# A change to a kernel

A Trainium2 kernel in raw Bass. Each change is traced through the code before it is run; then its result is given, and at the end why.

## The inputs

From the reference program:

~~~python
D_MODEL = 1024
BATCH = 1
SEQ = 256
DEPTH = 2
RMS_EPS = 1e-6
CHUNK = 128
A_HEADS = 4
A_HEAD_DIM = D_MODEL // 8
A_WIDTH = A_HEADS * A_HEAD_DIM
B_GROUP = 16
B_WIDTH = D_MODEL // 2
B_GROUPS = B_WIDTH // B_GROUP
B_STATE = 64
DT_MIN = 1e-3
DT_MAX = 1e-1
AB_IN = 2 * A_WIDTH + B_WIDTH
AB_OUT = A_WIDTH + B_WIDTH
C_HEADS = 8
QK_NOPE = 128
QK_ROPE = 64
V_HEAD = 128
Q_LORA = 384
KV_LORA = 256
C_IN = Q_LORA + KV_LORA + QK_ROPE
ROPE_THETA = 10000.0
Q_BLOCK = 128
D_FF = 2816
N_EXPERTS = 8
TOP_K = 2
D_FF_EXPERT = 3584
MOE_BLOCK = 128
kernel_name = "hybrid_sgu_s5_mla_moe_encoder"
~~~

The reference program's inputs, by name, type and shape:

~~~text
x: float32 [1, 256, 1024]
c: float32 [1, 1024]
ada_w: float32 [2, 1024, 6144]
ada_b: float32 [2, 6144]
norm_mix_g: float32 [2, 1024]
norm_ffn_g: float32 [2, 1024]
final_g: float32 [1024]
ab_w_in: float32 [1, 1024, 1536]
sgu_v_g: float32 [1, 4, 128]
sgu_w_s: float32 [1, 4, 128, 128]
sgu_b_s: float32 [1, 4, 128]
s5_lam_re: float32 [1, 2, 32, 64]
s5_lam_im: float32 [1, 2, 32, 64]
s5_log_dt: float32 [1, 2, 32]
s5_b_re: float32 [1, 2, 32, 64, 16]
s5_b_im: float32 [1, 2, 32, 64, 16]
s5_c_re: float32 [1, 2, 32, 16, 64]
s5_c_im: float32 [1, 2, 32, 16, 64]
s5_d: float32 [1, 512]
s5_w_glu: float32 [1, 512, 512]
ab_w_out: float32 [1, 1024, 1024]
ffn_w1: float32 [1, 1024, 2816]
ffn_w3: float32 [1, 1024, 2816]
ffn_w2: float32 [1, 2816, 1024]
mla_w_in: float32 [1, 1024, 704]
mla_q_norm_g: float32 [1, 384]
mla_kv_norm_g: float32 [1, 256]
mla_w_uq: float32 [1, 384, 1536]
mla_w_ukv: float32 [1, 256, 2048]
mla_w_o: float32 [1, 1024, 1024]
moe_w_router: float32 [1, 1024, 8]
moe_w1: float32 [1, 8, 1024, 3584]
moe_w3: float32 [1, 8, 1024, 3584]
moe_w2: float32 [1, 8, 3584, 1024]
~~~

## The kernel

This version passes the check below. Parts that the changes do not touch are left out, as marked.

~~~python
import concourse.bass as bass
from concourse import mybir
from contextlib import ExitStack
F32 = mybir.dt.float32
I32 = mybir.dt.int32
ALU = mybir.AluOpType
ACT = mybir.ActivationFunctionType
AX = mybir.AxisListType
P = 128
D, T = 1024, 256
KD, TT = D // P, T // P
EPS = 1e-6
HEADS_A = 4
STATE, GROUPS = 64, 32
QUADS = 4
S5_TILES = 32
BATCHES = S5_TILES // 2
F_DENSE = 2816 // P
HEADS, QT, KVT = 8, 3, 2
SCALE = (128 + 64) ** -0.5
E_N = 8
F_CHUNKS = 3584 // 512
SPILL = 3
BLOCKS = E_N + SPILL
SLOTS, ITEM = 7, 4096
TWO_PI = 6.283185307179586
ROUND = 12582912.0
OFF = 4096.0
SIZES = ([8 * 512] * 4 + [8 * 512] * 3 + [8 * 512] * 20 + [4 * 512] + [8 * 512] * 2
# ... lines 30 to 32 left out
I_MOE = 55
MOE_ITEMS = 3 * F_CHUNKS
COLS = {}
def _cols(table, spec):
    at = 0
    for name, n in spec:
        table[name] = (at, at + n)
        at += n
    return at
N_KEEP = _cols(COLS, [("c", 8), ("ada_b", 96), ("g_mix", 16), ("g_ffn", 16), ("g_fin", 8), ("g_sgu", 4),
                      ("d_skip", 4), ("g_q", 3), ("g_kv", 2), ("half_pi", 1), ("ident", P), ("step", 8), ("down", 8)])
COLS_A = {}
N_A = _cols(COLS_A, [("c_re", S5_TILES * 32), ("c_im", S5_TILES * 32),
                     ("lam_re", 32), ("lam_im", 32), ("log_dt", 32), ("w_s", 512), ("b_s", 512), ("iota", T)])
COLS_C = {}
N_C = _cols(COLS_C, [("cos", T), ("sin", T), ("rot", P)])
COLS_D = {}
N_D = _cols(COLS_D, [("router", 64), ("iota_s", P), ("tri", P)])
def trunk(nc, x_in, keep_in, a_in, b_in, c_in, d_in, pre_in, moe_in, out, upto=4):
    ctx = ExitStack()
    with ctx:
        def sb(name, shape, dt=F32):
            return ctx.enter_context(nc.sbuf_tensor(name, shape, dt))
        def sem(name):
            return ctx.enter_context(nc.semaphore(name))
# ... lines 58 to 63 left out
        cs = sb("cs", [P, KD])
        cs_rows = sb("cs_rows", [P, KD, 32])
        mod = sb("mod", [P, 96])
        gain = sb("gain", [P, 4, KD])
        var = sb("var", [P, T])
        rstd = sb("rstd", [P, T])
        ARENA = 17040
        arena = sb("arena", [P, ARENA])
        psum = ctx.enter_context(nc.psum_tensor("psum", [P, 8, 512], F32))
        bank = [psum[:, i, :] for i in range(8)]
        def kp(name):
            a, b = COLS[name]
            return keep[:, a:b]
        ident = kp("ident")
        class Phase:
            def __init__(self):
                self.at = 0
            def cut(self, *shape):
                n = 1
                for s in shape:
                    n *= s
                v = arena[:, self.at:self.at + n]
                self.at += n
                assert self.at <= ARENA, self.at
                if len(shape) == 2:
                    v = v.rearrange("p (a b) -> p a b", a=shape[0])
                if len(shape) == 3:
                    v = v.rearrange("p (a b c) -> p a b c", a=shape[0], b=shape[1])
                return v
        ph = Phase()
        pa = ph.cut(N_A)
        def ka(name):
            a, b = COLS_A[name]
            return pa[:, a:b]
        c_re = ka("c_re").rearrange("p (a b) -> p a b", a=32)
        c_im = ka("c_im").rearrange("p (a b) -> p a b", a=32)
        w_s = ka("w_s").rearrange("p (a b) -> p a b", a=4)
        b_s = ka("b_s").rearrange("p (a b) -> p a b", a=4)
        iota_t = ka("iota")
        ua = ph.cut(4, T)
        va = ph.cut(TT, 512)
        ub = ph.cut(4, T)
        ub_rev = ph.cut(4, T)
        small = ph.cut(12, 32)
        dt, mag, th, whole_th, s1, c1, fr, fi, tmp_a, tmp_b, den, tmp_c = (small[:, i, :] for i in range(12))
        vstat = ph.cut(8)
        tab_s = ph.cut(2, 2, T)
        tab_c = ph.cut(2, 2, T)
        turn = ph.cut(2, 2, T)
        whole = ph.cut(2, T)
        part = ph.cut(2, T)
        xre = ph.cut(2, 2, T)
        xim = ph.cut(2, 2, T)
        row = ph.cut(2, P)
        b_mat = ph.cut(2, 8, P)
        ab = h
        t1, t2, zr, zi = (sq[:, 2 * i:2 * i + 2, :] for i in range(4))
        s_tmp = sq[:, 0:2, :]
        ph = Phase()
        silu_f = ph.cut(4, T)
        act_f = ph.cut(4, T)
        ph = Phase()
        pc = ph.cut(N_C)
        cos_t, sin_t, rot = (pc[:, COLS_C[n][0]:COLS_C[n][1]] for n in ("cos", "sin", "rot"))
        z = ph.cut(6, T)
        var2 = ph.cut(2, T)
        rstd2 = ph.cut(2, T)
        k_rope = ph.cut(T)
        qn = ph.cut(HEADS, T)
        qr = ph.cut(4, T)
        kn = ph.cut(HEADS, T)
        vv = ph.cut(TT, D)
        rope_tmp = ph.cut(4, T)
        probs = ph.cut(2, TT, T)
        probs_t = ph.cut(2, TT, T)
        rmax = ph.cut(2, 2)
        rsum = ph.cut(2, 2)
        rinv = ph.cut(2, 2)
        att = h
        ph = Phase()
        pd = ph.cut(N_D)
        router = pd[:, 0:64].rearrange("p (k e) -> p k e", k=KD)
        iota_s, tri = (pd[:, COLS_D[n][0]:COLS_D[n][1]] for n in ("iota_s", "tri"))
        h_tok = ph.cut(TT, D)
        pick = ph.cut(BLOCKS, TT, P)
        spread = ph.cut(BLOCKS, T)
        g_pick = ph.cut(TT, P)
        hg = ph.cut(KD, P)
        silu_e = ph.cut(2, 512)
        act_e = ph.cut(2, 512)
        act_t = ph.cut(2, 512)
        ye = ph.cut(D)
        y_moe = ph.cut(KD, T)
        rt = ph.cut(24, TT, E_N)
        logit, is1, key, one1, rest, is2, one2, taken, pos, gate, gsel, cnt, over, rank, r_tmp = (
            rt[:, i] for i in range(15))
        top = ph.cut(8, TT)
        gates = ph.cut(6, TT)
        spill_at = ph.cut(SPILL, TT)
        spill_gate = ph.cut(SPILL, TT)
        spill_info = ph.cut(8)
        spill_int = ctx.enter_context(nc.sbuf_tensor("spill_int", [1, 8], I32))
        x_in_s, keep_s, pa_s, pc_s, pd_s = (sem(n) for n in ("x_loaded", "keep_loaded", "a_loaded", "c_loaded", "d_loaded"))
        item_in = [sem(f"item_in{i}") for i in range(SLOTS)]
        items_used = sem("items_used")
        act_own, dve_own, pool_own = sem("act_own"), sem("dve_own"), sem("pool_own")
        cs_ready, ones_ready = sem("cs_ready"), sem("ones_ready")
        sq_ready, ss_ready, var_ready, rstd_ready, xn_ready, h_act, h_dve = (
            sem(n) for n in ("sq_ready", "ss_ready", "var_ready", "rstd_ready", "xn_ready", "h_act", "h_dve"))
        row_ready, row_copied = sem("row_ready"), sem("row_copied")
        col_ready, col_used, mod_ready = sem("col_ready"), sem("col_used"), sem("mod_ready")
        b_loaded = [sem("b_loaded0"), sem("b_loaded1")]
        uvb_ready, uvb_act = sem("uvb_ready"), sem("uvb_act")
        rev_ready = sem("rev_ready")
        vvar_ready, vstd_ready, v_ready = sem("vvar_ready"), sem("vstd_ready"), sem("v_ready")
        s_ready, s_used = sem("s_ready"), sem("s_used")
        exps_ready, angle_ready, sc1_ready = sem("exps_ready"), sem("angle_ready"), sem("sc1_ready")
        turn_ready, tab_ready = sem("turn_ready"), sem("tab_ready")
        cmat_ready = sem("cmat_ready")
        vw_ready, vw_used, xs_ready, c_done, yq_ready, tab_used = (
            sem(n) for n in ("vw_ready", "vw_used", "xs_ready", "c_done", "yq_ready", "tab_used"))
        gelu_ready, glu_ready, sig_ready, ab_ready = (sem(n) for n in ("gelu_ready", "glu_ready", "sig_ready", "ab_ready"))
        proj_ready, x_updated = sem("proj_ready"), sem("x_updated")
        up_ready, silu_ready, actf_ready, down_done = (sem(n) for n in ("up_ready", "silu_ready", "actf_ready", "down_done"))
        z_ready, z_act, zsq_ready, zss_ready, zvar_ready, zstd_ready, lat_ready = (
            sem(n) for n in ("z_ready", "z_act", "zsq_ready", "zss_ready", "zvar_ready", "zstd_ready", "lat_ready"))
        rk_done, rq_done, qk_mm, qk_act, qk_dve, rope_ready = (
            sem(n) for n in ("rk_done", "rq_done", "qk_mm", "qk_act", "qk_dve", "rope_ready"))
        score_ready, max_ready, exp_ready, probs_ready, pt_mm, pt_ready, o_mm, o_ready = (
            sem(n) for n in ("score_ready", "max_ready", "exp_ready", "probs_ready", "pt_mm", "pt_ready", "o_mm", "o_ready"))
        logit_mm, taken_ready, pos_mm, gexp_ready, gdiff_ready, pick_ready, g_ready, spread_mm, spread_ready = (
            sem(n) for n in ("logit_mm", "taken_ready", "pos_mm", "gexp_ready", "gdiff_ready", "pick_ready", "g_ready",
                             "spread_mm", "spread_ready"))
        tok_mm, tok_act, tok_dve, spill_ready = sem("tok_mm"), sem("tok_act"), sem("tok_dve"), sem("spill_ready")
        hg_mm, hg_act, hg_dve = sem("hg_mm"), sem("hg_act"), sem("hg_dve")
        eup, esilu, eact, etr, etr_copied, ydone, ye_act, ye_dve, sc_mm, y_added = (
            sem(n) for n in ("eup", "esilu", "eact", "etr", "etr_copied", "ydone", "ye_act", "ye_dve", "sc_mm", "y_added"))
        moe_done = sem("moe_done")
        stored = sem("stored")
        block = ctx.enter_context(nc.Block())
        ADA_OF = [(4 + 2 * b, 2) if b < 4 else (8 + b, 1) for b in range(BATCHES)]
        SS_BANK = [2, 4, 0, 6, 0]
        N_NORM = {1: 1, 2: 2, 3: 3, 4: 4}[upto]
        def job_out(job):
            if job < 4:
                return qn[:, 2 * job:2 * job + 2, :]
            if job < 6:
                return qr[:, 2 * (job - 4):2 * (job - 4) + 2, :]
            if job < 10:
                return kn[:, 2 * (job - 6):2 * (job - 6) + 2, :]
            return vv[:, (job - 10) // 2, ((job - 10) % 2) * 512:((job - 10) % 2) * 512 + 512]
        def pick_at(b, i):
            flat = pick.rearrange("p a b c -> p (a b c)")
            return flat[:, bass.ds(b * (TT * P) + i * P, P)]
        def spread_at(b):
            flat = spread.rearrange("p a b -> p (a b)")
            return flat[:, bass.ds(b * T, T)]
        @block.sync
        def _(eng):
            eng.dma_start(keep[:, :], keep_in).then_inc(keep_s, 16)
            eng.dma_start(x[:, :, :], x_in).then_inc(x_in_s, 16)
            limit = [0, 30, 48, 55, 55][upto]
            for i in range(limit):
                if i >= SLOTS:
                    eng.wait_ge(items_used, i - SLOTS + 1)
                n = SIZES[i]
                eng.dma_start(ring[:, i % SLOTS, 0:n], pre_in[i, :, 0:n]).then_inc(item_in[i % SLOTS], 16)
                if i == 3:
                    eng.dma_start(pa, a_in).then_inc(pa_s, 16)
            if upto == 4:
                def expert_items(e, b):
                    for m in range(MOE_ITEMS):
                        i = I_MOE + m
                        eng.wait_ge(items_used, b * MOE_ITEMS + (i - SLOTS + 1))
                        eng.dma_start(ring[:, i % SLOTS, :], moe_in[e, m]).then_inc(item_in[i % SLOTS], 16)
                expert_items(0, 0)
                with eng.Fori(1, E_N) as b:
                    expert_items(b, b)
                eng.wait_ge(spill_ready, 1)
                more = eng.value_load(spill_int[0:1, 0:1], min_val=0, max_val=SPILL)
                with eng.If(more > 0):
                    with eng.Fori(0, more) as j:
                        e = eng.value_load(spill_int[0:1, bass.ds(j + 1, 1)], min_val=0, max_val=E_N - 1)
                        expert_items(e, j + E_N)
            eng.wait_ge(h_dve, N_NORM + 1)
            eng.dma_start(out, h[:, :, :]).then_inc(stored, 16)
            eng.wait_ge(stored, 16)
        @block.gpsimd
        def _(eng):
            own = [0]
            def link(ins):
                own[0] += 1
                ins.then_inc(pool_own, 1)
                eng.wait_ge(pool_own, own[0])
            eng.dma_start(b_mat[:, 0], b_in[0]).then_inc(b_loaded[0], 16)
            eng.wait_ge(pa_s, 16)
            eng.wait_ge(angle_ready, 1)
            for b in range(BATCHES):
                q, dr, jp = b // 4, (b // 2) % 2, b % 2
                n = b // 2 + 1
                if b % 2 == 0 and n < BATCHES // 2:
                    if n >= 2:
                        eng.wait_ge(vw_ready, 2 * (n - 1))
                    eng.dma_start(b_mat[:, n % 2], b_in[n]).then_inc(b_loaded[n % 2], 16)
                tiles = [dr * 16 + q * 4 + 2 * jp + i for i in range(2)]
                for i, t in enumerate(tiles):
                    ins = eng.tensor_scalar(part[:, i, :], iota_t, th[:, t:t + 1], None, ALU.mult)
                link(ins)
                link(eng.tensor_scalar(whole, part, ROUND, ROUND, ALU.add, ALU.subtract))
                if b >= 2:
                    eng.wait_ge(tab_ready, b - 1)
                eng.tensor_tensor(turn[:, b % 2], part, whole, ALU.subtract).then_inc(turn_ready, 1)
                eng.wait_ge(turn_ready, b + 1)
            if upto >= 3:
                eng.wait_ge(x_updated, 2 * KD)
                eng.dma_start(pc, c_in).then_inc(pc_s, 16)
            if upto == 4:
                eng.wait_ge(x_updated, 3 * KD)
                eng.dma_start(pd, d_in).then_inc(pd_s, 16)
        @block.scalar
        def _(eng):
            own = [0]
            def link(ins):
                own[0] += 1
                ins.then_inc(act_own, 1)
                eng.wait_ge(act_own, own[0])
            def copy_row(a):
                eng.wait_ge(row_ready, a + 1)
                if a >= 2:
                    eng.wait_ge(col_ready, a - 1)
                eng.activation(row[:, a % 2, :], bank[a % 2][:, 0:P], ACT.Copy).then_inc(row_copied, 1)
            def norm(n, final=False):
                if n == 0:
                    eng.wait_ge(x_in_s, 16)
                else:
                    eng.wait_ge(x_updated, KD * n)
                eng.activation(sq[:, :, :], x[:, :, :], ACT.Square).then_inc(sq_ready, 1)
                if n == 0:
                    return
                norm_root(n)
                norm_apply(n, final)
            def norm_root(n):
                eng.wait_ge(var_ready, n + 1)
                eng.activation(rstd[:, :], var[:, :], ACT.Sqrt).then_inc(rstd_ready, 1)
            def norm_apply(n, final=False):
                if final:
                    return
                eng.wait_ge(xn_ready, n + 1)
                eng.wait_ge(mod_ready, 1 + (n > 0))
                sh = (n // 2) * 48 + (n % 2) * 24
                for k in range(0, KD, 2):
                    ins = eng.activation(h[:, k, :], sq[:, k, :], ACT.Identity, bias=mod[:, sh + k:sh + k + 1],
                                         scale=gain[:, n, k:k + 1])
                ins.then_inc(h_act, 1)
            eng.wait_ge(keep_s, 16)
            link(eng.activation(cs[:, :], kp("c"), ACT.Silu))
            eng.activation(cs_rows[:, :, :], cs[:, :].unsqueeze(2).to_broadcast([P, KD, 32]), ACT.Copy).then_inc(cs_ready, 1)
            norm(0)
            for a in range(4):
                copy_row(a)
            norm_root(0)
            norm_apply(0)
            eng.wait_ge(pa_s, 16)
            link(eng.activation(dt, ka("log_dt"), ACT.Exp))
            eng.wait_ge(sc1_ready, 1)
            eng.activation(mag, tmp_a, ACT.Exp).then_inc(exps_ready, 1)
            eng.wait_ge(angle_ready, 1)
            eng.activation(s1, th, ACT.Sin, scale=TWO_PI)
            link(eng.activation(tmp_b, th, ACT.Abs))
            eng.activation(c1, tmp_b, ACT.Sin, bias=kp("half_pi"), scale=-TWO_PI).then_inc(exps_ready, 1)
            def tables(b):
                eng.wait_ge(turn_ready, b + 1)
                if b >= 2:
                    eng.wait_ge(tab_used, b - 1)
                link(eng.activation(tab_s[:, b % 2], turn[:, b % 2], ACT.Sin, scale=TWO_PI))
                link(eng.activation(turn[:, b % 2], turn[:, b % 2], ACT.Abs))
                eng.activation(tab_c[:, b % 2], turn[:, b % 2], ACT.Sin, bias=kp("half_pi"), scale=-TWO_PI)\
                    .then_inc(tab_ready, 1)
            for i in range(2):
                eng.wait_ge(uvb_ready, i + 1)
                eng.activation(ub[:, 2 * i:2 * i + 2, :], bank[6 + i].rearrange("p (a b) -> p a b", a=2), ACT.Copy)\
# ... lines 345 to 355 left out
            eng.activation(vstat, vstat, ACT.Sqrt).then_inc(vstd_ready, 1)
            for b in range(BATCHES):
                for i in range(ADA_OF[b][1]):
                    copy_row(ADA_OF[b][0] + i)
                if b + 2 < BATCHES:
                    tables(b + 2)
            eng.wait_ge(yq_ready, QUADS)
# ... lines 363 to 375 left out
            if upto >= 3:
# ... lines 377 to 384 left out
                for job in range(0, 14, 2):
                    eng.wait_ge(qk_mm, job + 1)
                    eng.activation(job_out(job), bank[job % 4][:, :] if job >= 10 else
                                   bank[job % 4][:, :].rearrange("p (a b) -> p a b", a=2), ACT.Copy).then_inc(qk_act, 1)
                for hd in range(HEADS + 1):
# ... lines 390 to 420 left out
                    def silu(c):
                        eng.wait_ge(eup, b * F_CHUNKS + c + 1)
                        if c >= 2:
                            eng.wait_ge(eact, b * F_CHUNKS + c - 1)
                        eng.activation(silu_e[:, c % 2, :], bank[2 * (c % 2)][:, :], ACT.Silu).then_inc(esilu, 1)
# ... lines 426 to 436 left out
        def _(eng):
            own = [0]
            def link(ins):
                own[0] += 1
                ins.then_inc(dve_own, 1)
                eng.wait_ge(dve_own, own[0])
            def norm(n, final=False):
                eng.wait_ge(ss_ready, n + 1)
                link(eng.tensor_scalar(var[:, :], bank[SS_BANK[n]][:, 0:T], 1.0 / D, EPS, ALU.mult, ALU.add))
                eng.reciprocal(var[:, :], var[:, :]).then_inc(var_ready, 1)
                if n == 0:
                    return
                norm_apply(n, final)
            def norm_apply(n, final=False):
                eng.wait_ge(rstd_ready, n + 1)
                eng.tensor_tensor(sq[:, :, :], x[:, :, :], rstd[:, :].unsqueeze(1).to_broadcast([P, KD, T]), ALU.mult)\
                    .then_inc(xn_ready, 1)
                eng.wait_ge(xn_ready, n + 1)
                if final:
                    for k in range(KD):
                        ins = eng.tensor_scalar(h[:, k, :], sq[:, k, :], kp("g_fin")[:, k:k + 1], None, ALU.mult)
                else:
                    sh = (n // 2) * 48 + (n % 2) * 24
                    for k in range(1, KD, 2):
                        ins = eng.tensor_scalar(h[:, k, :], sq[:, k, :], gain[:, n, k:k + 1], mod[:, sh + k:sh + k + 1],
                                                ALU.mult, ALU.add)
                ins.then_inc(h_dve, 1)
            def make_gain(n):
                sc = (n // 2) * 48 + (n % 2) * 24 + 8
                g = kp("g_mix" if n % 2 == 0 else "g_ffn")[:, (n // 2) * 8:(n // 2) * 8 + 8]
                return eng.scalar_tensor_tensor(gain[:, n, :], mod[:, sc:sc + 8], 1.0, g, ALU.add, ALU.mult)
            def residual(count, gate_at, base_bank, ready, done):
                for m in range(KD):
                    eng.wait_ge(ready, done(m))
                    eng.scalar_tensor_tensor(x[:, m, :], bank[base_bank + m // 2][:, (m % 2) * T:(m % 2) * T + T],
                                             mod[:, gate_at + m:gate_at + m + 1], x[:, m, :], ALU.mult, ALU.add)\
                        .then_inc(x_updated, 1)
            def take_columns(a):
                eng.wait_ge(col_ready, a + 1)
                eng.tensor_tensor(mod[:, 4 * a:4 * a + 4], bank[a % 2][:, P:2 * P:32], kp("ada_b")[:, 4 * a:4 * a + 4],
                                  ALU.add).then_inc(col_used, 1)
                eng.wait_ge(col_used, a + 1)
            eng.memset(ones[:, :], 1.0).then_inc(ones_ready, 1)
            eng.wait_ge(keep_s, 16)
            norm(0)
            for a in range(4):
                take_columns(a)
            link(make_gain(0))
            eng.sem_inc(mod_ready, 1)
            norm_apply(0)
            eng.wait_ge(pa_s, 16)
            eng.wait_ge(act_own, 2)
            eng.tensor_tensor(tmp_a, ka("lam_re"), dt, ALU.mult).then_inc(sc1_ready, 1)
            link(eng.tensor_tensor(th, ka("lam_im"), dt, ALU.mult))
            link(eng.tensor_scalar(th, th, 1.0 / TWO_PI, None, ALU.mult))
            link(eng.tensor_scalar(whole_th, th, ROUND, ROUND, ALU.add, ALU.subtract))
            eng.tensor_tensor(th, th, whole_th, ALU.subtract).then_inc(angle_ready, 1)
            def output_matrices():
                eng.wait_ge(exps_ready, 2)
                link(eng.tensor_tensor(s1, s1, mag, ALU.mult))
                link(eng.tensor_tensor(c1, c1, mag, ALU.mult))
                link(eng.tensor_scalar(c1, c1, 1.0, None, ALU.subtract))
                lr, li = ka("lam_re"), ka("lam_im")
                link(eng.tensor_tensor(tmp_a, lr, lr, ALU.mult))
                link(eng.tensor_tensor(tmp_b, li, li, ALU.mult))
                link(eng.tensor_tensor(den, tmp_a, tmp_b, ALU.add))
                link(eng.reciprocal(den, den))
                link(eng.tensor_tensor(tmp_a, c1, lr, ALU.mult))
                link(eng.tensor_tensor(tmp_b, s1, li, ALU.mult))
                link(eng.tensor_tensor(tmp_a, tmp_a, tmp_b, ALU.add))
                link(eng.tensor_tensor(fr, tmp_a, den, ALU.mult))
                link(eng.tensor_tensor(tmp_a, s1, lr, ALU.mult))
                link(eng.tensor_tensor(tmp_b, c1, li, ALU.mult))
                link(eng.tensor_tensor(tmp_a, tmp_a, tmp_b, ALU.subtract))
                link(eng.tensor_tensor(fi, tmp_a, den, ALU.mult))
                w1 = sq[:, 0:4, :].rearrange("p a (b c) -> p (a b) c", c=32)
                w2 = sq[:, 4:8, :].rearrange("p a (b c) -> p (a b) c", c=32)
                frb = fr.unsqueeze(2).to_broadcast([P, 32, 32])
                fib = fi.unsqueeze(2).to_broadcast([P, 32, 32])
                link(eng.tensor_tensor(w1, c_re, frb, ALU.mult))
                link(eng.tensor_tensor(w2, c_re, fib, ALU.mult))
                link(eng.tensor_tensor(c_re, c_im, fib, ALU.mult))
                link(eng.tensor_tensor(c_re, w1, c_re, ALU.subtract))
                link(eng.tensor_tensor(c_im, c_im, frb, ALU.mult))
                eng.scalar_tensor_tensor(c_im, c_im, -1.0, w2, ALU.mult, ALU.subtract).then_inc(cmat_ready, 1)
                eng.wait_ge(cmat_ready, 1)
            def norm_v():
                eng.wait_ge(uvb_act, 6)
                vsq = sq[:, 0:4, :].rearrange("p a (b c) -> p (a b) c", c=P)
                v8 = va.rearrange("p a (b c) -> p (a b) c", c=P)
                link(eng.tensor_tensor(vsq, v8, v8, ALU.mult))
                link(eng.tensor_reduce(vstat, vsq, AX.X, ALU.add))
                link(eng.tensor_scalar(vstat, vstat, 1.0 / P, EPS, ALU.mult, ALU.add))
                eng.reciprocal(vstat, vstat).then_inc(vvar_ready, 1)
                eng.wait_ge(vstd_ready, 1)
                eng.tensor_tensor(v8, v8, vstat.unsqueeze(2).to_broadcast([P, 8, P]), ALU.mult).then_inc(v_ready, 1)
            eng.wait_ge(uvb_act, 2)
            for i in range(4):
                ins = eng.tensor_copy(ub_rev[:, i, :], ub[:, i, ::-1])
            ins.then_inc(rev_ready, 1)
            eng.wait_ge(h_act, 1)
            def gating():
                for g in range(HEADS_A):
                    eng.wait_ge(s_ready, g // 2 + 1)
                    src = bank[6 + g // 2][:, (g % 2) * T:(g % 2) * T + T].rearrange("p (a b) -> p a b", a=TT)
                    dst = s_tmp[:, g % 2, :].rearrange("p (a b) -> p a b", a=TT)
                    link(eng.scalar_tensor_tensor(dst, src, kp("g_sgu")[:, g:g + 1],
                                                  b_s[:, g, :].unsqueeze(1).to_broadcast([P, TT, P]), ALU.mult, ALU.add))
                    ins = eng.tensor_tensor(ab[:, g, :], ua[:, g, :], s_tmp[:, g % 2, :], ALU.mult)
                    link(ins)
                eng.sem_inc(s_used, 1)
            def combine(q):
                eng.wait_ge(c_done, 4 * (q + 1))
                yb = bank[6 + q % 2]
                link(eng.scalar_tensor_tensor(ab[:, 4 + q, :], ub[:, q, :], kp("d_skip")[:, q:q + 1], yb[:, 0:T],
                                              ALU.mult, ALU.add))
                eng.tensor_tensor(ab[:, 4 + q, :], ab[:, 4 + q, :], yb[:, T:2 * T][:, ::-1], ALU.add).then_inc(yq_ready, 1)
                eng.wait_ge(yq_ready, q + 1)
            for b in range(BATCHES):
                q, dr, jp = b // 4, (b // 2) % 2, b % 2
                tiles = [dr * 16 + q * 4 + 2 * jp + i for i in range(2)]
                first = 2 + 2 * (b % 2)
                v_ps = psum[:, first:first + 2, 0:T]
                w_ps = psum[:, first:first + 2, T:2 * T]
                s, c = tab_s[:, b % 2], tab_c[:, b % 2]
                eng.wait_ge(vw_ready, b + 1)
                eng.wait_ge(tab_ready, b + 1)
                eng.tensor_tensor(zr, v_ps, c, ALU.mult)
                eng.tensor_tensor(t1, w_ps, s, ALU.mult)
                eng.tensor_tensor(zi, w_ps, c, ALU.mult)
                eng.tensor_tensor(t2, v_ps, s, ALU.mult).then_inc(vw_used, 1)
                eng.wait_ge(vw_used, b + 1)
                eng.tensor_tensor(zr, zr, t1, ALU.add)
                link(eng.tensor_tensor(zi, zi, t2, ALU.subtract))
                for i, t in enumerate(tiles):
                    m = mag[:, t:t + 1].to_broadcast([P, T])
                    eng.tensor_tensor_scan(zr[:, i, :], m, zr[:, i, :], 0.0, ALU.mult, ALU.add)
                    ins = eng.tensor_tensor_scan(zi[:, i, :], m, zi[:, i, :], 0.0, ALU.mult, ALU.add)
                link(ins)
                if b >= 2:
                    eng.wait_ge(c_done, b - 1)
                eng.tensor_tensor(t1, zr, c, ALU.mult)
                link(eng.tensor_tensor(t2, zi, s, ALU.mult))
                link(eng.tensor_tensor(xre[:, b % 2], t1, t2, ALU.subtract))
                eng.tensor_tensor(t1, zr, s, ALU.mult)
                eng.tensor_tensor(t2, zi, c, ALU.mult).then_inc(tab_used, 1)
                eng.wait_ge(tab_used, b + 1)
                eng.tensor_tensor(xim[:, b % 2], t1, t2, ALU.add).then_inc(xs_ready, 1)
                eng.wait_ge(xs_ready, b + 1)
                if b == 0:
                    output_matrices()
                if b == 1:
                    norm_v()
                    gating()
                if b % 4 == 0 and b:
                    combine(b // 4 - 1)
                if b == 1:
                    take_columns(4)
                for i in range(ADA_OF[b][1]):
                    if b:
                        take_columns(ADA_OF[b][0] + i - 1)
            combine(QUADS - 1)
            take_columns(23)
            make_gain(1)
            make_gain(2)
            link(make_gain(3))
            eng.sem_inc(mod_ready, 1)
            eng.wait_ge(glu_ready, 2)
            for i in range(2):
                eng.wait_ge(sig_ready, i + 1)
                eng.tensor_tensor(ab[:, 4 + 2 * i:6 + 2 * i, :], ab[:, 4 + 2 * i:6 + 2 * i, :], ub[:, 2 * i:2 * i + 2, :],
                                  ALU.mult).then_inc(ab_ready, 1)
            residual(1, 16, 4, proj_ready, lambda m: m + 1)
            norm(1, upto == 1)
            if upto >= 2:
                for f in range(F_DENSE):
                    eng.wait_ge(silu_ready, f + 1)
                    if f >= 4:
                        eng.wait_ge(down_done, f - 3)
                    eng.tensor_tensor(act_f[:, f % 4, :], silu_f[:, f % 4, :], bank[f % 4][:, T:2 * T], ALU.mult)\
                        .then_inc(actf_ready, 1)
                residual(2, 40, 4, down_done, lambda m: F_DENSE)
                norm(2, upto == 2)
            if upto >= 3:
                eng.wait_ge(pc_s, 16)
                eng.wait_ge(zss_ready, 1)
                eng.tensor_scalar(var2[:, 0, :], bank[4][:, 0:T], 1.0 / (QT * P), EPS, ALU.mult, ALU.add)
                link(eng.tensor_scalar(var2[:, 1, :], bank[4][:, T:2 * T], 1.0 / (KVT * P), EPS, ALU.mult, ALU.add))
                eng.reciprocal(var2, var2).then_inc(zvar_ready, 1)
                eng.wait_ge(rk_done, 1)
                eng.tensor_tensor(rope_tmp[:, 0, :], z[:, 5, :], cos_t, ALU.mult)
                link(eng.tensor_tensor(rope_tmp[:, 1, :], bank[5][:, 0:T], sin_t, ALU.mult))
                link(eng.tensor_tensor(k_rope, rope_tmp[:, 0, :], rope_tmp[:, 1, :], ALU.add))
                eng.wait_ge(zstd_ready, 1)
                for k in range(QT + KVT):
                    g = kp("g_q")[:, k:k + 1] if k < QT else kp("g_kv")[:, k - QT:k - QT + 1]
                    ins = eng.scalar_tensor_tensor(z[:, k, :], z[:, k, :], g, rstd2[:, int(k >= QT), :], ALU.mult, ALU.mult)
                ins.then_inc(lat_ready, 1)
                for job in range(1, 14, 2):
                    eng.wait_ge(qk_mm, job + 1)
                    eng.tensor_copy(job_out(job), bank[job % 4][:, :] if job >= 10 else
                                    bank[job % 4][:, :].rearrange("p (a b) -> p a b", a=2)).then_inc(qk_dve, 1)
                eng.wait_ge(rq_done, 1)
                for i in range(2):
                    c2 = cos_t.unsqueeze(1).to_broadcast([P, 2, T])
                    s2 = sin_t.unsqueeze(1).to_broadcast([P, 2, T])
                    link(eng.tensor_tensor(rope_tmp[:, 0:2, :], qr[:, 2 * i:2 * i + 2, :], c2, ALU.mult))
                    link(eng.tensor_tensor(rope_tmp[:, 2:4, :], bank[4 + i][:, :].rearrange("p (a b) -> p a b", a=2), s2, ALU.mult))
                    link(eng.tensor_tensor(qr[:, 2 * i:2 * i + 2, :], rope_tmp[:, 0:2, :], rope_tmp[:, 2:4, :], ALU.add))
                eng.sem_inc(rope_ready, 1)
                for hd in range(HEADS + 2):
                    if hd < HEADS:
                        eng.wait_ge(score_ready, hd + 1)
                        if hd >= 2:
                            eng.wait_ge(exp_ready, hd - 1)
                        link(eng.tensor_reduce(rmax[:, hd % 2, :], bank[hd % 2][:, :].rearrange("p (a b) -> p a b", a=2),
                                               AX.X, ALU.max))
                        eng.tensor_scalar(rmax[:, hd % 2, :], rmax[:, hd % 2, :], -SCALE, None, ALU.mult).then_inc(max_ready, 1)
                        eng.wait_ge(exp_ready, hd + 1)
                        link(eng.reciprocal(rinv[:, hd % 2, :], rsum[:, hd % 2, :]))
                        for i in range(TT):
                            ins = eng.tensor_scalar(probs[:, hd % 2, i, :], probs[:, hd % 2, i, :], rinv[:, hd % 2, i:i + 1],
                                                    None, ALU.mult)
                        ins.then_inc(probs_ready, 1)
                    if hd >= 2:
                        g = hd - 2
                        eng.wait_ge(o_mm, g + 1)
                        eng.tensor_copy(att[:, g, :], bank[4 + g % 2][:, 0:T]).then_inc(o_ready, 1)
                residual(3, 64, 0, proj_ready, lambda m: KD + m + 1)
                norm(3, upto == 3)
            if upto == 4:
                eng.wait_ge(pd_s, 16)
                for i in range(1, 4, 2):
                    eng.wait_ge(tok_mm, i + 1)
                    eng.tensor_copy(h_tok[:, i // 2, (i % 2) * 512:(i % 2) * 512 + 512], bank[i][:, :]).then_inc(tok_dve, 1)
                eng.wait_ge(logit_mm, 1)
                b3 = [P, TT, E_N]
                down = kp("down").unsqueeze(1).to_broadcast(b3)
                link(eng.tensor_copy(logit, bank[4][:, 0:16].rearrange("p (a b) -> p a b", a=TT)))
                def best(src, m, first):
                    link(eng.tensor_reduce(top[:, m, :], src, AX.X, ALU.max))
                    link(eng.tensor_tensor(is1, src, top[:, m, :].unsqueeze(2).to_broadcast(b3), ALU.is_equal))
                    link(eng.tensor_tensor(key, is1, down, ALU.mult))
                    link(eng.tensor_reduce(top[:, m + 1, :], key, AX.X, ALU.max))
                    link(eng.tensor_tensor(first, key, top[:, m + 1, :].unsqueeze(2).to_broadcast(b3), ALU.is_equal))
                best(logit, 0, one1)
                link(eng.scalar_tensor_tensor(rest, one1, -3.0e38, logit, ALU.mult, ALU.add))
                best(rest, 2, one2)
                eng.tensor_tensor(taken, one1, one2, ALU.add).then_inc(taken_ready, 1)
                eng.tensor_tensor(gates[:, 0, :], top[:, 2, :], top[:, 0, :], ALU.subtract).then_inc(gdiff_ready, 1)
                eng.wait_ge(gexp_ready, 1)
                link(eng.tensor_scalar(gates[:, 2, :], gates[:, 1, :], 1.0, None, ALU.add))
                link(eng.reciprocal(gates[:, 3, :], gates[:, 2, :]))
                link(eng.tensor_tensor(gates[:, 4, :], gates[:, 3, :], gates[:, 1, :], ALU.mult))
                link(eng.tensor_tensor(gate, one1, gates[:, 3, :].unsqueeze(2).to_broadcast(b3), ALU.mult))
                link(eng.tensor_tensor(gsel, one2, gates[:, 4, :].unsqueeze(2).to_broadcast(b3), ALU.mult))
                link(eng.tensor_tensor(gate, gate, gsel, ALU.add))
                eng.wait_ge(pos_mm, 1)
                link(eng.tensor_copy(pos, bank[5][:, 0:16].rearrange("p (a b) -> p a b", a=TT)))
                link(eng.tensor_scalar(r_tmp, taken, -OFF, OFF, ALU.mult, ALU.add))
                link(eng.tensor_tensor(pos, pos, r_tmp, ALU.add))
                link(eng.tensor_copy(cnt[:, 0, :], bank[5][:, 16:24]))
                link(eng.tensor_scalar(over[:, 0, :], cnt[:, 0, :], float(P), None, ALU.is_gt))
                link(eng.tensor_tensor_scan(rank[:, 0, :], kp("step"), over[:, 0, :], 0.0, ALU.mult, ALU.add))
                for j in range(SPILL):
                    link(eng.tensor_scalar(rest[:, 0, :], rank[:, 0, :], float(j + 1), None, ALU.is_equal))
                    link(eng.tensor_tensor(rest[:, 0, :], rest[:, 0, :], over[:, 0, :], ALU.mult))
                    ej = rest[:, 0, :].unsqueeze(1).to_broadcast(b3)
                    link(eng.tensor_tensor(key, pos, ej, ALU.mult))
                    link(eng.tensor_reduce(spill_at[:, j, :], key, AX.X, ALU.add))
                    link(eng.tensor_scalar(spill_at[:, j, :], spill_at[:, j, :], float(P), None, ALU.subtract))
                    link(eng.tensor_tensor(key, gate, ej, ALU.mult))
                    link(eng.tensor_reduce(spill_gate[:, j, :], key, AX.X, ALU.add))
                    link(eng.tensor_tensor(key[:, 0, :], rest[:, 0, :], kp("down"), ALU.mult))
                    link(eng.tensor_reduce(spill_info[:, j + 1:j + 2], key[:, 0, :], AX.X, ALU.add))
                    link(eng.tensor_scalar(spill_info[:, j + 1:j + 2], spill_info[:, j + 1:j + 2], -1.0, float(E_N),
                                           ALU.mult, ALU.add))
                    link(eng.tensor_scalar(spill_info[:, j + 1:j + 2], spill_info[:, j + 1:j + 2], float(E_N - 1), None, ALU.min))
                link(eng.tensor_copy(spill_info[:, 0:1], rank[:, 0, E_N - 1:E_N]))
                eng.tensor_copy(spill_int[0:1, 0:4], spill_info[0:1, 0:4]).then_inc(spill_ready, 1)
                for b in range(BLOCKS):
                    for i in range(TT):
                        at = pos[:, i, b:b + 1] if b < E_N else spill_at[:, b - E_N, i:i + 1]
                        ins = eng.tensor_scalar(pick[:, b, i, :], iota_s, at, None, ALU.is_equal)
                    ins.then_inc(pick_ready, 1)
                    eng.wait_ge(pick_ready, b + 1)
                    if b:
                        eng.wait_ge(spread_mm, b)
                    for i in range(TT):
                        gt = gate[:, i, b:b + 1] if b < E_N else spill_gate[:, b - E_N, i:i + 1]
                        ins = eng.tensor_scalar(g_pick[:, i, :], pick[:, b, i, :], gt, None, ALU.mult)
                    ins.then_inc(g_ready, 1)
                eng.memset(y_moe, 0.0).then_inc(y_added, 1)
                more = eng.value_load(spill_int[0:1, 0:1], min_val=0, max_val=SPILL)
                with eng.Fori(0, more + E_N) as b:
                    eng.wait_ge(hg_mm, b * 2 + 2)
                    eng.tensor_copy(hg[:, 4:8, :], bank[7][:, :].rearrange("p (a b) -> p a b", a=4)).then_inc(hg_dve, 1)
                    for c in range(F_CHUNKS):
# ... lines 735 to 752 left out
        def _(eng):
            def item(i, k):
                eng.wait_ge(item_in[i % SLOTS], 16 * (i // SLOTS + 1))
                n = SIZES[i]
                return ring[:, i % SLOTS, 0:n].rearrange("p (k n) -> p k n", k=k)
            def norm_sum(n):
                eng.wait_ge(sq_ready, n + 1)
                for k in range(KD):
                    ins = eng.matmul(bank[SS_BANK[n]][:, 0:T], ones[:, :], sq[:, k, :], start=k == 0, stop=k == KD - 1)
                ins.then_inc(ss_ready, 1)
            def ada(a):
                i = a if a < 4 else I_ADA2 + a - 4
                w = item(i, KD)
                if a >= 2:
                    eng.wait_ge(col_used, a - 1)
                for k in range(KD):
                    for j in range(4):
                        ins = eng.matmul(bank[a % 2][32 * j:32 * j + 32, 0:P], cs_rows[:, k, :], w[:, k, j * P:(j + 1) * P],
                                         start=k == 0, stop=k == KD - 1, tile_position=(0, 32 * j))
                ins.then_inc(row_ready, 1)
                eng.wait_ge(row_ready, a + 1)
                eng.sem_inc(items_used, 1)
            def ada_turn(a):
                eng.wait_ge(row_copied, a + 1)
                eng.transpose(bank[a % 2][:, P:2 * P], row[:, a % 2, :], ident).then_inc(col_ready, 1)
            def h_ready(n):
                eng.wait_ge(h_act, n + 1)
                eng.wait_ge(h_dve, n + 1)
# ... lines 781 to 789 left out
            def tiles4(i, base, ready):
                w = item(i, KD)
                for m in range(4):
                    for k in range(KD):
                        ins = eng.matmul(bank[base + m // 2][:, (m % 2) * T:(m % 2) * T + T], w[:, k, m * P:(m + 1) * P],
                                         h[:, k, :], start=k == 0, stop=k == KD - 1)
                    if m == 3:
                        ins.then_inc(items_used, 1)
                        eng.wait_ge(items_used, i + 1)
                        eng.sem_inc(ready, 1)
                    elif m == 1:
                        ins.then_inc(ready, 1)
            def b_products(b):
# ... lines 803 to 810 left out
                if dr:
                    eng.wait_ge(rev_ready, 1)
                src = ub_rev if dr else ub
                for i in range(2):
                    for o in range(2):
# ... lines 816 to 818 left out
            def c_products(b):
                q, dr, jp = b // 4, (b // 2) % 2, b % 2
                eng.wait_ge(xs_ready, b + 1)
                if q >= 2 and b % 4 == 0:
                    eng.wait_ge(yq_ready, q - 1)
                for mat, xs in ((c_re, xre), (c_im, xim)):
                    for i in range(2):
                        r, t = 32 * (2 * jp + i), dr * 16 + q * 4 + 2 * jp + i
                        ins = eng.matmul(bank[6 + q % 2][r:r + 32, dr * T:(dr + 1) * T], mat[:, t, :], xs[:, b % 2, i, :],
                                         start=xs is xre, stop=xs is xim, tile_position=(0, r))
                ins.then_inc(c_done, 1)
# ... lines 830 to 840 left out
            eng.sem_inc(items_used, 1)
            for b in range(BATCHES):
                for i in range(ADA_OF[b][1]):
                    a = ADA_OF[b][0] + i
                    ada(a)
                    if a > 4:
# ... lines 847 to 858 left out
                c_products(b)
                if b + 2 < BATCHES:
                    b_products(b + 2)
            ada_turn(23)
# ... lines 863 to 872 left out
            def project(first, src, base, count):
                for i in range(2):
                    w = item(first + i, KD)
                    for m in range(4):
                        t = 4 * i + m
                        for k in range(KD):
                            ins = eng.matmul(bank[base + t // 2][:, (t % 2) * T:(t % 2) * T + T], w[:, k, m * P:(m + 1) * P],
                                             src[:, k, :], start=k == 0, stop=k == KD - 1)
                        if t % 2:
                            ins.then_inc(proj_ready, 2)
                    eng.wait_ge(proj_ready, count + 4 * i + 4)
                    eng.sem_inc(items_used, 1)
# ... lines 885 to 925 left out
            if upto >= 3:
                h_ready(2)
                wa, wb = item(I_MLA, KD), item(I_MLA + 1, KD)
                for m in range(6):
                    w = wa[:, :, m * P:(m + 1) * P] if m < 4 else wb[:, :, (m - 4) * P:(m - 3) * P]
                    for k in range(KD):
                        ins = eng.matmul(bank[1 + m // 2][:, (m % 2) * T:(m % 2) * T + T], w[:, k, :], h[:, k, :],
# ... lines 933 to 946 left out
                def job_begin(job):
                    if job >= 4:
                        if job % 2 == 0:
                            eng.wait_ge(qk_act, job // 2 - 1)
                        else:
                            eng.wait_ge(qk_dve, job // 2 - 1)
                def two_tiles(job, w, kt, src0, col):
                    job_begin(job)
                    for i in range(2):
                        for k in range(kt):
                            ins = eng.matmul(bank[job % 4][:, i * T:(i + 1) * T], w[:, k, col + i * P:col + (i + 1) * P],
                                             z[:, src0 + k, :], start=k == 0, stop=k == kt - 1)
                    ins.then_inc(qk_mm, 1)
# ... lines 960 to 985 left out
                def scores(hd):
                    if hd >= 2:
                        eng.wait_ge(exp_ready, hd - 1)
                    r = 64 * (hd % 2)
                    for i in range(TT):
                        o = bank[hd % 2][:, i * T:(i + 1) * T]
                        eng.matmul(o, qn[:, hd, i * P:(i + 1) * P], kn[:, hd, :], start=True, stop=False)
                        ins = eng.matmul(o, qr[r:r + 64, hd // 2, i * P:(i + 1) * P], k_rope[r:r + 64, :], start=False, stop=True)
                    ins.then_inc(score_ready, 1)
                def turn_probs(hd):
                    eng.wait_ge(probs_ready, hd + 1)
                    if hd >= 2:
                        eng.wait_ge(pt_ready, hd - 1)
                    for kt in range(TT):
                        for i in range(TT):
                            ins = eng.transpose(bank[2 + hd % 2][:, kt * T + i * P:kt * T + (i + 1) * P],
                                                probs[:, hd % 2, i, kt * P:(kt + 1) * P], ident)
                    ins.then_inc(pt_mm, 1)
                def values(hd):
                    eng.wait_ge(pt_ready, hd + 1)
                    if hd >= 2:
                        eng.wait_ge(o_ready, hd - 1)
                    for kt in range(TT):
                        ins = eng.matmul(bank[4 + hd % 2][:, 0:T], vv[:, kt, hd * P:(hd + 1) * P], probs_t[:, hd % 2, kt, :],
                                         start=kt == 0, stop=kt == TT - 1)
                    ins.then_inc(o_mm, 1)
# ... lines 1012 to 1022 left out
            if upto == 4:
# ... lines 1024 to 1053 left out
                with eng.Fori(0, more + E_N) as b:
                    def e_item(m, k):
                        i = I_MOE + m
                        eng.wait_ge(item_in[i % SLOTS], b * (16 * MOE_ITEMS // SLOTS) + 16 * (i // SLOTS + 1))
                        return ring[:, i % SLOTS, :].rearrange("p (k n) -> p k n", k=k)
# ... lines 1059 to 1081 left out
                    def e_turn(c):
                        eng.wait_ge(eact, b * F_CHUNKS + c + 1)
                        if c >= 1:
                            eng.wait_ge(etr_copied, b * F_CHUNKS + c)
                        for f in range(4):
                            ins = eng.transpose(bank[6 + c % 2][:, f * P:(f + 1) * P], act_e[:, c % 2, f * P:(f + 1) * P], ident)
                        ins.then_inc(etr, 1)
                    def e_down(c):
# ... lines 1090 to 1096 left out
                        if c < F_CHUNKS - 1:
                            ins.then_inc(items_used, 1)
                        else:
                            ins.then_inc(ydone, 1)
                            eng.wait_ge(ydone, b + 1)
# ... lines 1102 to 1121 left out
UP_ITEM, DOWN_ITEM, MOE_ORDER = [0] * F_CHUNKS, [0] * F_CHUNKS, []
# ... lines 1123 to 1131 left out
def layout(inp):
# ... lines 1133 to 1135 left out
    def col(v):
        return np.asarray(v, f).reshape(-1, P).T
    def tiles(w, n):
        k = w.shape[0] // P
        return w.reshape(k, P, w.shape[1]).transpose(1, 0, 2).reshape(P, -1)
# ... lines 1141 to 1143 left out
    def put(dst, table, name, v):
        s, e = table[name]
        dst[:, s:e] = v
# ... lines 1147 to 1184 left out
    put(pc, COLS_C, "cos", np.tile(np.cos(ang), (4, 1)))
    put(pc, COLS_C, "sin", np.tile(np.concatenate([-np.sin(ang), np.sin(ang)]), (2, 1)))
# ... lines 1187 to 1197 left out
    def item(i, w):
        pre[i, :, 0:w.shape[1]] = w
    for layer in range(2):
        for j in range(12):
            n = layer * 12 + j
            item(n if n < 4 else I_ADA2 + n - 4, tiles(a["ada_w"][layer][:, j * 512:(j + 1) * 512], 512))
    for j, i in enumerate((I_U, I_V, I_B)):
        item(i, tiles(a["ab_w_in"][0][:, j * 512:(j + 1) * 512], 512))
# ... lines 1206 to 1225 left out
    for n, (which, c) in enumerate(MOE_ORDER):
        w = a["moe_" + which][0]
        if which == "w2":
            moe[:, n] = w[:, c * 512:(c + 1) * 512].reshape(E_N, 4, P, D).transpose(0, 2, 1, 3).reshape(E_N, P, ITEM)
        else:
            moe[:, n] = w[:, :, c * 512:(c + 1) * 512].reshape(E_N, KD, P, 512).transpose(0, 2, 1, 3).reshape(E_N, P, ITEM)
    out["moe"] = moe
    return out
def program(nc, shapes, upto=4):
    args = [nc.dram_tensor(f"in_{n}", s, F32, kind="ExternalInput").ap() for n, s in shapes.items()]
    out = nc.dram_tensor("out_0", (P, KD, T), F32, kind="ExternalOutput").ap()
    trunk(nc, *args, out, upto=upto)
def kernel(**inputs):
    import numpy as np
    import concourse.bacc as bacc
    from concourse.bass_utils import run_bass_kernel_spmd
    arrays = layout(inputs)
    nc = bacc.Bacc("TRN2", target_bir_lowering=False, num_devices=1)
    program(nc, {n: arrays[n].shape for n in ("x", "keep", "pa", "pb", "pc", "pd", "pre", "moe")})
    r = run_bass_kernel_spmd(nc, [{f"in_{n}": v for n, v in arrays.items()}], core_ids=[0])
    y = np.asarray(r.results[0]["out_0"])
    return np.ascontiguousarray(y.transpose(1, 0, 2).reshape(D, T).T).reshape(1, T, D)
~~~

## The check

Each version is built for the chip and then run in the instruction-level simulator with its race detector on. The run must end, and the outputs must be finite and agree with the reference within bounds. A version can fail by a data race, a semaphore race, a deadlock, NaN or inf, wrong values, a read of memory that it has not written, or a refusal by the build. The simulator fills memory that was never written with NaN and refuses most reads of bytes that still belong to an earlier tile. The race detector takes semaphore waits and drains, with what follows from them, as order. Queue order serves between TensorE's matmuls and transposes, except in the row-tile case below; on another engine it does not order a compute instruction's write after an earlier compute instruction's read, whatever the distance. It also counts as data races, when nothing orders them, two engines on one PSUM bank and 32-partition quadrant, reads included; two matmuls from different row tiles of one tiling mode into one bank and quadrant; and two Pool instructions in which different Q7 cores both read or both write the same 16 partitions, the cores being counted from each operand's start partition. A wait on an engine's compute instruction covers its earlier compute instructions. Most reads of SBUF or PSUM bytes last written under another tensor's name are refused, padding included.

## Change 1, to the kernel above

~~~diff
--- before.py
+++ after.py
@@ -201,7 +201,7 @@
         moe_done = sem("moe_done")
         stored = sem("stored")
         block = ctx.enter_context(nc.Block())
-        ADA_OF = [(4 + 2 * b, 2) if b < 4 else (8 + b, 1) for b in range(BATCHES)]
+        ADA_OF = [(4 + b + b // 4, 2 if b % 4 == 3 else 1) for b in range(BATCHES)]
         SS_BANK = [2, 4, 0, 6, 0]
         N_NORM = {1: 1, 2: 2, 3: 3, 4: 4}[upto]
         def job_out(job):
@@ -590,8 +590,6 @@
                     gating()
                 if b % 4 == 0 and b:
                     combine(b // 4 - 1)
-                if b == 1:
-                    take_columns(4)
                 for i in range(ADA_OF[b][1]):
                     if b:
                         take_columns(ADA_OF[b][0] + i - 1)
~~~

### Trace

1. Hunk 1 replaces `ADA_OF`, the (first item, count) list read by the S5 loops of scalar, vector and tensor. It touches banks 0 and 1, `row`, `mod`, and `row_ready`, `row_copied`, `col_ready`, `col_used` and `items_used`. Hunk 2 removes the vector engine's `if b == 1: take_columns(4)`.

2. Does the new list cover items 4 to 23 once each, in order? `4 + b + b // 4` gives b=0: 4; b=1: 5; b=2: 6; b=3: 7, 8; b=4: 9; b=7: 12, 13; b=8: 14; b=11: 17, 18; b=12: 19; b=15: 22, 23. That is 12 single trips and 4 double ones, 20 items without a gap. The old list also held 20, so `I_ADA2 + a - 4` meets the ring items in the same order.

3. Is a column group lost or taken twice after hunk 2? The loop calls `take_columns(ADA_OF[b][0] + i - 1)` when b is nonzero: b=1: 4; b=2: 5; b=3: 6, 7; b=4: 8; b=7: 11, 12; b=15: 21, 22. Then `take_columns(23)` follows. Under the old list trip 0 had two items, so trip 1 had to take 4 separately before 5 and 6. With one item in trip 0 the formula supplies 4 itself. `eng.wait_ge(col_used, a + 1)` therefore stays exact.

4. Can the first trips deadlock? Tensor b=0 runs `ada(4)`, which needs `col_used` 3, reached before the loop. Vector b=1 runs `norm_v()`, `gating()`, then `take_columns(4)`, waiting for `col_ready` 5. That comes from `ada_turn(4)`. The body under `if a > 4:` is left out; the printed loop and the closing `ada_turn(23)` fit a turn of a-1, placing turn 4 after `ada(5)` in tensor b=1. `ada(5)` needs `col_used` 4, already reached. To leave b=0, `c_products(0)` needs `xs_ready` 1, from vector b=0. The source of `s_ready` and any wait on `s_used` are left out, but both gating and its `s_used` increment precede `take_columns(4)`, so those lines gain no dependence on the later turn through vector order.

5. Does a double trip close a cycle? At tensor b=3, `ada(7)` needs `col_used` 6, meaning group 5, taken in vector b=2. Turn 6 follows it. `ada(8)` needs `col_used` 7, meaning group 6, first in vector b=3's loop. Vector b=3 needs `vw_ready` 4 from `b_products(3)`, called in tensor b=1; `tab_ready` 4 from `tables(3)` in scalar b=1; and `c_done` 2 from `c_products(1)`. All come earlier. Group 7 then needs turn 7, after `ada(8)`. The chain moves forward.

6. Does `combine` interfere? Vector b=4 calls `combine(0)` before `take_columns(8)`, waiting for `c_done` 4 from tensor b=3. Tensor b=3 needs only group 6, from vector b=3, so it finishes. Tensor b=4 runs `ada(9)` on `col_used` 8, group 7, also from vector b=3. At b=7, `ada(13)` needs group 11, first in vector b=7; `c_products(7)` then releases `combine(1)` at vector b=8.

7. Does scalar stall the tables? At scalar b=7, `copy_row(12)` and `copy_row(13)` precede `tables(9)`. Row 13 needs vector b=7, which uses `tables(7)`, issued in scalar b=5. `tables(9)` needs `tab_used` 8, from vector b=7. At b=15, `ada(23)` needs group 21, first in vector b=15, while `b_products(15)` and `c_products(13)` were issued in b=13.

8. Are banks 0 and 1 and `row` still ordered? `ada(a)` rewrites bank a%2 after `col_used` a-1; that group's column read follows its turn, which follows its `row_copied`. This covers scalar's and vector's earlier reads, as the Trainium skill's PSUM page requires for engines sharing a bank and quadrant. `copy_row(a)` rewrites `row[a % 2]` only after `col_ready` a-1, turn a-2. None of these waits depends on items per trip.

9. Does ring pacing or `mod` change? Each `ada` waits for `row_ready` a+1 before `sem_inc(items_used, 1)`, so slots free in the same order. `mod` columns 16 to 95 are complete by `take_columns(23)`, before the later gains and residual; norm 0 uses groups 0 to 3 only.

10. The forecast is a pass. The riskiest new access is the second `ada` of a double trip overwriting a bank that vector reads in the same trip; `eng.wait_ge(col_used, a - 1)` orders it, and step 5 shows the wait can be met. The remaining doubt lies in the omitted tensor lines after `if a > 4:`.

Verdict before the run: it passes the check (chance of passing: 93 in 100).

### Result

The version passed the check.

## Why change 1 passed

A near version failed with a data race:

~~~text
PsumBankConflict: PSUM bank conflict (core 0): DVE READ(psum) and the earlier PE WRITE(psum) both use PSUM bank 0, partitions 0-31, and nothing orders them: the earlier instruction is PE instruction #318 and engine DVE is only synchronized with PE instructions through #309.
Prior Instruction I-2834 :  PE Matmult wait:S[col_used]>=5 out=[dt.float32@psum_set:[[4096, 32], [1, 128]]] in=[dt.float32@ring_set+8192:[[28672, 128], [1, 128]], dt.float32@cs_rows_set:[[256, 128], [1, 32]]] start_tensor_calc=True stop_tensor_calc=False tile_size=(128, 32) tile_position=(0, 0) 
[cut]
~~~

From that version to this one:

~~~diff
--- before.py
+++ after.py
@@ -591,6 +591,4 @@
                 if b % 4 == 0 and b:
                     combine(b // 4 - 1)
-                if b == 1:
-                    take_columns(4)
                 for i in range(ADA_OF[b][1]):
                     if b:
~~~

The riskiest point is that `col_used` is a bare count. `ada(a)` overwrites bank `a % 2` after `eng.wait_ge(col_used, a - 1)`, which means "group a-2 has been read" only if each group is taken exactly once, in order. The new `ADA_OF` starts with one item in trip 0, so trip 1's `take_columns(ADA_OF[b][0] + i - 1)` already gives group 4. Removing `if b == 1: take_columns(4)` keeps the count exact.

The near version kept those two lines, so group 4 was taken twice in trip 1. The first take raises `col_used` to 5, which meets the wait of `ada(6)`: it may write bank 0. The second take's `col_ready` wait of 5 is already met, so it reads bank 0 with no order against those matmuls. The message prints a PE write to bank 0 with `S[col_used]>=5` and a DVE read. The PE side fits `ada(6)`; the DVE instruction is cut from the print, but is likely the second take.

In the kernel before the change the same lines were needed: trip 0 had two items and trip 1's loop gave only 5 and 6. The deciding rule is the checker's and the PSUM page's: two engines on one bank and quadrant must be ordered.

On a chip. No chip run of this version is shown, and a pass in the simulator leaves that open.

The trace in hindsight. The forecast was right. Step 3 decided it: one take per group, with 4 supplied by the loop. Step 8 joined that to the bank by tying `ada(a)` to `col_used` a-1.

Step 6 is false in "Tensor b=3 needs only group 6": `c_products(3)` also waits for `xs_ready` 4. Vector b=3 gives that before `combine(0)`, so the conclusion stands. The other numbers recount correctly.

Steps 4, 5 and 10 rested on the left-out lines under `if a > 4:`. The pass settles for the simulated run that those lines fit the new list without deadlock or race.

To carry over. When work items are redistributed over loop trips and a bare semaphore count guards a shared PSUM bank, recount that every item is consumed exactly once, including special-case takes outside the inner loop: an extra take releases the writer early.
